# A change to a kernel

A Trainium2 kernel in raw Bass. Each change is traced through the code before it is run; then its result is given, and at the end why.

## The inputs

From the reference program:

~~~python
D_MODEL = 1024
BATCH = 1
SEQ = 512
DEPTH = 2
HEAD_DIM = 64
HEADS_A = 8
VDIM_A = 2 * HEAD_DIM
WIDTH_A = HEADS_A * VDIM_A
DILATED_GROUPS = ((128, 1), (512, 4), (2048, 16))
N_GROUPS_B = 3
HEADS_PER_GROUP_B = 4
HEADS_B = N_GROUPS_B * HEADS_PER_GROUP_B
WIDTH_B = HEADS_PER_GROUP_B * HEAD_DIM
D_FF = 4 * D_MODEL
ROPE_THETA = 500000.0
ROT_FRACTION = 4
Q_BLOCK = 128
EPS = 1e-6
NEG_INF = -1e30
Q_A_COLS = HEADS_A * 2 * HEAD_DIM
K_A_COLS = HEADS_A * 2 * HEAD_DIM
V_A_COLS = HEADS_A * VDIM_A
QKV_B_COLS = HEADS_B * HEAD_DIM
GATE_COLS = 2 * D_MODEL
IN_COLS = Q_A_COLS + K_A_COLS + V_A_COLS + 3 * QKV_B_COLS + GATE_COLS
IN_SPLITS = (
    Q_A_COLS,
    Q_A_COLS + K_A_COLS,
    Q_A_COLS + K_A_COLS + V_A_COLS,
    Q_A_COLS + K_A_COLS + V_A_COLS + QKV_B_COLS,
    Q_A_COLS + K_A_COLS + V_A_COLS + 2 * QKV_B_COLS,
    Q_A_COLS + K_A_COLS + V_A_COLS + 3 * QKV_B_COLS,
)
DEPTH_2 = 1
GRID_W = 64
CTX_LEN = 256
N_MOD = 6
MLA_HEADS = 4
MLA_NOPE = 128
def setup_inputs(seed=0):
    out = dict(first_inputs(seed))
    for name, value in second_inputs(seed + 1).items():
        if name != "x":
            out[name + "_2"] = value
    return out
def setup_inputs(seed=0):
    import zlib
    import numpy as np
    out = dict(_drawn_inputs(seed))
    spreads = {}
    factors = {'norm_mix_g': 8.0,
     'norm_mlp_g': 2.691,
     'qk_gain_a': 8.0,
     'lambda_a': 8.0,
     'subln_g_a': 8.0,
     'qk_gain_b': 8.0,
     'gate_bias': 8.0,
     'ctx_2': 6.885,
     'c_ctx_2': 3.566,
     'b_ada_2': 8.0,
     'g_norm1_2': 32.764,
     'g_cq_2': 47.748,
     'w_uq_2': 4.277,
     'g_ckv_2': 56.733,
     'g_qn_2': 42.21,
     'g_kn_2': 45.189,
     'conv_qk_2': 21.878,
     'b_igate_2': 64.0,
     'b_fgate_2': 4.682,
     'g_mlstm_2': 64.0,
     'g_norm2_2': 64.0}
    for name, (base, spread) in spreads.items():
        noise = np.random.default_rng([zlib.crc32(name.encode()), seed]).standard_normal(out[name].shape)
        drawn = base * np.exp(spread * noise) if base else spread * noise
        out[name] = __import__('jax').numpy.asarray(drawn.astype(out[name].dtype))
    for name, factor in factors.items():
        out[name] = (out[name] * factor).astype(out[name].dtype)
    return out
~~~

## The kernel

This version passes the check below. Parts that the changes do not touch are left out, as marked.

~~~python
from contextlib import ExitStack, contextmanager
import numpy as np
import concourse.bass as bass
from concourse import mybir
F32 = mybir.dt.float32
F32R = mybir.dt.float32r
I32 = mybir.dt.int32
U32 = mybir.dt.uint32
BF16 = mybir.dt.bfloat16
ACT = mybir.ActivationFunctionType
ALU = mybir.AluOpType
X = mybir.AxisListType.X
# ... lines 13 to 21 left out
HEADS_A = 8
# ... lines 23 to 80 left out
def bank(ps, i, n=BANK):
# ... lines 82 to 92 left out
A_FIRST, B_FIRST = 24, 88
A_STEPS, B_STEPS = HEADS_A * TB, 4 * TB
# ... lines 95 to 183 left out
def mix_stage(nc, M, V, E, d, layer, norm):
    s = V.small
    names = ([f"raw_here{n}" for n in range(RAWS)] +
             ["hi_done", "lo_dve", "lo_pool", "tile_used", "unit_done", "freed_even", "freed_odd", "squared", "summed",
              "rooted", "roped", "qk_turned", "turned", "o_turned", "ob_turned", "turned_back", "scored", "peaked", "exped",
              "weighed", "valued", "o_taken", "o_squared", "o_ms", "o_rooted", "o_normed", "z_ready", "b_taken", "ob_high",
# ... lines 190 to 192 left out
    with stage(nc, *names) as (block, *sems):
        raw_here = sems[:RAWS]
        (hi_done, lo_dve, lo_pool, tile_used, unit_done, freed_even, freed_odd, squared, summed,
         rooted, roped, qk_turned, turned, o_turned, ob_turned, turned_back, scored, peaked, exped,
         weighed, valued, o_taken, o_squared, o_ms, o_rooted, o_normed, z_ready, b_taken, ob_high,
# ... lines 198 to 248 left out
            sp.wait_ge(mixed, KB)
            for j in range(4):
                sp.dma_start(E.tiles[:, j], d["w_up"][layer * FB + j]).then_inc(next_here[j], 16)
        @block.gpsimd
        def _(pool):
            for i in LATE:
                n = width(i)
                pool.wait_ge(hi_done, i + 1)
                pool.tensor_tensor(V.w[:, LO, i % SLOTS_W, 0:n], V.raw[:, i % RAWS, 0:n], V.w[:, HI, i % SLOTS_W, 0:n],
                                   ALU.subtract).then_inc(lo_pool, 1)
            add_squares(pool, squares, total, sq_made, sq_added)
        @block.tensor
        def _(pe):
            back = 0
            qk_back = {}
            def group(u, k):
                kind, _, _, b = unit_kind(u)
                if k == 0 and u >= 6:
                    pe.wait_ge(freed[u % 2], u // 2 if u >= 10 else u // 2 - 1 if u >= 8 else 1)
                if kind == "G":
                    i = u
                    if k == 0:
                        pe.wait_ge(*lo_count(i))
                    for n, (x, y) in enumerate(PASSES):
                        last = pe.matmul(proj(u), V.w[:, x, i % SLOTS_W, k * P:(k + 1) * P], M.H[:, y, k],
                                         start=k + n == 0, stop=k == KB - 1 and n == 2)
                else:
                    i = u // 4 * 4 + k // 2
                    if b == 0 and k % 2 == 0:
                        pe.wait_ge(*lo_count(i))
                    n_cols = width(i) // 2
                    for n, (x, y) in enumerate(PASSES):
                        last = pe.matmul(proj(u, n_cols), M.H[:, x, k, b * P:(b + 1) * P],
                                         V.w[:, y, i % SLOTS_W, k % 2 * n_cols:(k % 2 + 1) * n_cols],
                                         start=k + n == 0, stop=k == KB - 1 and n == 2)
                    if b == 3 and k % 2 == 1 and k < KB - 1:
                        last.then_inc(tile_used, 1)
                if k == KB - 1:
                    last.then_inc(unit_done, 1)
            def a_scores(n):
                h, b = a_step(n)
                if n >= 2:
                    pe.wait_ge(exped, 2 * (n - 1))
                if n % 16 == 0:
                    pe.wait_ge(turned_back, qk_back[12 * (n // 16) + 7])
                q, k = V.aq[n // 16], V.ak[n // 16]
                for c in range(2):
                    last = pe.matmul(bank(M.ps, 2 + 2 * (n % 2) + c), q[c * 64:(c + 1) * 64, h % 4, b * P:(b + 1) * P],
                                     k[c * 64:(c + 1) * 64, h % 4, :], start=True, stop=True)
                last.then_inc(scored, 1)
            def b_scores(n):
                pair, hh, b = b_step(n)
                rows = slice(hh * 64, hh * 64 + 64)
                o = (2 + 2 * (n % 2)) * BANK
                if n >= 2:
                    pe.wait_ge(peaked, A_STEPS + n - 1)
                else:
                    pe.wait_ge(exped, 2 * A_STEPS)
                if n % 8 == 0:
                    pe.wait_ge(turned_back, qk_back[24 + 12 * pair + 7])
                q, k = V.bq[pair], V.bk[pair]
                pe.matmul(M.ps[:, o:o + T], q[rows, 0, b * P:(b + 1) * P], k[rows, 0, :], start=True, stop=True)
                for g in (1, 2):
                    last = pe.matmul(M.ps[:, o + T + (g - 1) * P:o + T + g * P], q[rows, g, b * P:(b + 1) * P],
                                     k[rows, g, b * P:(b + 1) * P], start=True, stop=True)
                last.then_inc(scored, 1)
            def a_turns(n):
                pe.wait_ge(weighed, n + 1)
                for c in range(TB):
                    last = pe.transpose(M.ps[:, SIX + c * P:SIX + (c + 1) * P], V.wa[:, n % 2, c * P:(c + 1) * P],
                                        M.ident[:, :])
                last.then_inc(turned, 1)
            def b_turns(n):
                pe.wait_ge(exped, 2 * A_STEPS + n + 1)
                pe.wait_ge(o_taken, A_STEPS)
                if n:
                    pe.wait_ge(b_taken, n)
                for c in range(6):
                    last = pe.transpose(M.ps[:, SIX + c * P:SIX + (c + 1) * P], V.pb[:, n % 2, c * P:(c + 1) * P],
                                        M.ident[:, :])
                last.then_inc(turned, 1)
            def a_values(n):
                h, b = a_step(n)
                if n >= 4:
                    pe.wait_ge(o_taken, n - 3)
                if n % 16 == 0:
                    pe.wait_ge(freed_even, (12 * (n // 16) + 12) // 2)
                    pe.wait_ge(freed_odd, (12 * (n // 16) + 12) // 2)
                for c in range(TB):
                    last = pe.matmul(M.ps[:, SEVEN + b * P:SEVEN + (b + 1) * P], V.waT[:, n % 2, c * P:(c + 1) * P],
                                     V.av[n // 16][:, c, h % 4 * P:(h % 4 + 1) * P], start=c == 0, stop=c == TB - 1)
                last.then_inc(valued, 1)
            def b_values(n):
                pair, hh, b = b_step(n)
                if n % 8 == 0:
                    pe.wait_ge(freed_even, (24 + 12 * pair + 12) // 2)
                    pe.wait_ge(freed_odd, (24 + 12 * pair + 12) // 2)
                o = SEVEN + 256 + n % 4 * 64
                for c in range(6):
                    g, kb = (0, c) if c < TB else (c - TB + 1, b)
                    last = pe.matmul(M.ps[:, o:o + 64], V.pbT[:, n % 2, c * P:(c + 1) * P],
                                     V.bv[pair][:, kb, g * P + hh * 64:g * P + hh * 64 + 64], start=c == 0, stop=c == 5)
                last.then_inc(valued, 1)
            pe.matmul(M.ps[:, SIX:SIX + 2], M.ones[:, :], M.lam[:, :], start=True, stop=True).then_inc(lam_summed, 1)
            for j in range(HALVES):
                first = A_FIRST if j < B_FIRST else B_FIRST
                n, odd = divmod(j - first, 2)
                in_a, in_b = A_FIRST <= j < B_FIRST, B_FIRST <= j < B_FIRST + 2 * B_STEPS
                if in_a and not odd:
                    if n == 0:
                        a_scores(0)
                    if n + 1 < A_STEPS:
                        a_scores(n + 1)
                if in_b and not odd:
                    if n == 0:
                        b_scores(0)
                    if n + 1 < B_STEPS:
                        b_scores(n + 1)
                if j < OPENING:
                    pe.wait_ge(h_ready, j + 1)
                    for b in range(TB):
                        group(b, j)
                else:
                    for kg in range(groups_until(j), groups_until(j + 1)):
                        group(kg // KB, kg % KB)
                if (in_a or in_b) and not odd:
                    if back:
                        pe.wait_ge(turned_back, back)
                    if in_b and 10 <= n:
                        pe.wait_ge(ob_low, 1)
                    if in_a:
                        a_turns(n)
                    else:
                        b_turns(n)
                    back += 1
                if (in_a or in_b) and odd:
                    pe.wait_ge(turned_back, back)
                    if in_a:
                        a_values(n)
                    else:
                        b_values(n)
                for u in turned_after(j):
                    kind = unit_kind(u)[0]
                    if back:
                        pe.wait_ge(turned_back, back)
                    if in_b and n >= 10:
                        pe.wait_ge(ob_low, 1)
                    pe.wait_ge(roped, qk_count(u) + 1)
                    for c in range(4 if kind == "A" else 3):
                        last = pe.transpose(M.ps[:, SIX + c * P:SIX + (c + 1) * P],
                                            V.qn[:, qk_count(u) % 2, c * P:(c + 1) * P], M.ident[:, :])
                    last.then_inc(qk_turned, 1)
                    back += 1
                    qk_back[u] = back
                if j % 2 == 1:
                    if j >= A_FIRST + 11 and (j - A_FIRST - 11) % 8 == 0 and (j - A_FIRST - 11) // 8 < HEADS_A:
                        h = (j - A_FIRST - 11) // 8
                        pe.wait_ge(turned_back, back)
                        pe.wait_ge(o_normed, h + 1)
                        for c in range(TB):
                            last = pe.transpose(M.ps[:, SIX + c * P:SIX + (c + 1) * P], V.o[:, h % 2, c, :], M.ident[:, :])
                        last.then_inc(o_turned, 1)
                        back += 1
                    if j in (B_FIRST + 19, B_FIRST + 35):
                        pair = (j - B_FIRST - 19) // 16
                        pe.wait_ge(turned_back, back)
                        pe.wait_ge(b_taken, 8 * pair + 8)
                        for c in range(TB):
# ... lines 417 to 457 left out
        def _(act):
# ... lines 459 to 532 left out
                for c in range(2):
                    at = h % 2 * 8 + b * 2 + c
                    act.activation(V.pa[:, n % 2, c], bank(M.ps, 2 + 2 * (n % 2) + c), ACT.Exp,
                                   bias=s["peak_a"][:, n % 2 * 2 + c:n % 2 * 2 + c + 1],
                                   accum_out=s["za"][:, at:at + 1]).then_inc(exped, 1)
            def b_exp(n):
                act.wait_ge(peaked, A_STEPS + n + 1)
                if n >= 2:
                    act.wait_ge(turned, A_STEPS + n - 1)
                    act.wait_ge(z_ready, n - 1)
                else:
                    act.wait_ge(weighed, A_STEPS)
                    act.wait_ge(turned, A_STEPS)
                act.activation(V.pb[:, n % 2], V.sb[:, n % 2], ACT.Exp, bias=s["peak_b"][:, n % 2:n % 2 + 1], scale=-1.0,
                               accum_out=s["zb"][:, n % 2:n % 2 + 1]).then_inc(exped, 1)
            def a_back(n):
                act.wait_ge(turned, n + 1)
                if n >= 2:
                    act.wait_ge(valued, n - 1)
                act.copy(V.waT[:, n % 2], bank(M.ps, 6)).then_inc(turned_back, 1)
            def b_back(n):
                act.wait_ge(turned, A_STEPS + n + 1)
                act.wait_ge(valued, A_STEPS + n - 1 if n >= 2 else A_STEPS)
                act.copy(V.pbT[:, n % 2], M.ps[:, SIX:SIX + W_B]).then_inc(turned_back, 1)
            def a_post(n):
                h, b = a_step(n)
                act.wait_ge(o_taken, n + 1)
                step(act.activation(s["sq_o"][:, :], V.o[:, h % 2, b, :], ACT.Square,
                                    accum_out=s["ssq_o"][:, h % 2 * 4 + b:h % 2 * 4 + b + 1]))
                if b == TB - 1:
                    act.sem_inc(o_squared, 1)
            def head_root(h):
                act.wait_ge(o_ms, h + 1)
                if h:
                    act.wait_ge(o_rooted, h)
                    act.wait_ge(o_normed, h)
                step(act.activation(s["ln_o"][:, :], s["ms"][:, 0:4], ACT.Ln, bias=M.eps[:, 0:1], scale=1.0 / 128))
                act.activation(s["rs_o"][:, :], s["ln_o"][:, :], ACT.Exp, scale=-0.5).then_inc(o_rooted, 1)
            def b_post(n):
                pair, hh, b = b_step(n)
                act.wait_ge(valued, A_STEPS + n + 1)
                act.wait_ge(z_ready, n + 1)
                if n % 8 == 0:
                    act.wait_ge(o_turned, HEADS_A - 1 + pair)
                o = SEVEN + 256 + n % 4 * 64
                act.activation(V.o[:, pair, b, hh * 64:hh * 64 + 64], M.ps[:, o:o + 64], ACT.Identity,
                               scale=s["rzb"][:, n % 2:n % 2 + 1]).then_inc(b_taken, 1)
            high(0)
            high(1)
            for k in range(KB):
                entry_high(act, M, V.norm, shift_col, k, h_scaled, h_high)
                if k in (1, 3, 5):
                    high(2 + k // 2)
            act.wait_ge(lam_summed, 1)
            act.activation(M.lam[:, :], M.ps[:, SIX:SIX + 2], ACT.Exp).then_inc(lam_exped, 1)
            for j in range(HALVES + 1):
                first = A_FIRST if j <= B_FIRST else B_FIRST
                n, odd = divmod(j - first, 2)
                in_a, in_b = A_FIRST <= j < B_FIRST, B_FIRST <= j < B_FIRST + 2 * B_STEPS
                if j >= 20:
                    for u in back_before(j):
                        unit_back(u)
                if not odd:
                    if j >= A_FIRST + 12 and (j - A_FIRST - 12) % 8 == 0 and (j - A_FIRST - 12) // 8 < HEADS_A:
                        h = (j - A_FIRST - 12) // 8
                        act.wait_ge(o_turned, h + 1)
                        act.activation(V.oa[:, h], bank(M.ps, 6), ACT.Identity,
                                       scale=M.subln[:, 0:1]).then_inc(turned_back, 1)
                    if j in (B_FIRST + 20, B_FIRST + 36):
                        pair = (j - B_FIRST - 20) // 16
                        act.wait_ge(ob_turned, pair + 1)
                        act.copy(V.ob[:, HI, pair], bank(M.ps, 6)).then_inc(ob_high, 1)
                for u in chained(j):
                    unit_first(u)
                if j < 20:
                    for u in back_before(j):
                        unit_back(u)
                if not odd:
                    if in_a:
                        if n == 0:
# ... lines 613 to 618 stand in the diff
                            b_exp(0)
                        if m + 1 < B_STEPS:
                            b_exp(m + 1)
                    if A_FIRST < j <= B_FIRST:
                        a_post((j - A_FIRST) // 2 - 1)
                    if B_FIRST < j <= B_FIRST + 2 * B_STEPS:
                        b_post((j - B_FIRST) // 2 - 1)
                for u in chained(j):
                    unit_root(u)
# ... lines 628 to 635 stand in the diff
                    head_root((j - A_FIRST - 9) // 8)
            for m in range(KB):
                act.wait_ge(freed[m % 2], (GATE_UNIT + m) // 2 + 1)
                step(act.activation(V.gate[m], V.gate[m], ACT.Sigmoid))
                act.sem_inc(opened, 1)
            act.wait_ge(unit_done, WB_UNIT)
            for k in range(KB):
                act.copy(M.H[:, HI, k], V.oa[:, k]).then_inc(oa_high, 1)
            high(WB_TILE + SLOTS_W)
            for m in range(KB, 2 * KB):
                act.wait_ge(freed[m % 2], (GATE_UNIT + m) // 2 + 1)
                step(act.activation(V.gate[m], V.gate[m], ACT.Sigmoid))
                act.sem_inc(opened, 1)
            high(WB_TILE + 1 + SLOTS_W)
            for m in range(KB):
                high(WA_TILE + SLOTS_W + m)
                act.wait_ge(mixed, m + 1)
                act.copy(V.y[HI][:, m], V.qn[:, m % 2]).then_inc(y_high, 1)
            for i in range(WA_TILE + SLOTS_W + KB, TILES):
                high(i)
                square(i - WA_TILE - SLOTS_W - KB)
            for m in range(TILES - WA_TILE - SLOTS_W - KB, KB):
                if m < 7:
                    high_next(m - 3)
                square(m)
        @block.vector
        def _(dve):
            step = Steps(dve, dve_done)
            def low(i):
                if i in LATE:
                    return
                n = width(i)
                dve.wait_ge(hi_done, i + 1)
                dve.tensor_tensor(V.w[:, LO, i % SLOTS_W, 0:n], V.raw[:, i % RAWS, 0:n], V.w[:, HI, i % SLOTS_W, 0:n],
                                  ALU.subtract).then_inc(lo_dve, 1)
            def unit_sum(u):
                if not is_qk(u):
                    return
                heads = 8 if unit_kind(u)[0] == "A" else 6
                ssq, _ = slot(u)
                dve.wait_ge(squared, qk_count(u) + 1)
                dve.tensor_reduce(ssq[:, 0:heads], V.sq[:, 0:heads * 64].rearrange("p (h d) -> p h d", d=64), X,
                                  ALU.add).then_inc(summed, 1)
            def unit_rope(u):
                if not is_qk(u):
                    return
                kind, part, which, b = unit_kind(u)
                heads = 8 if kind == "A" else 6
                table = which if kind == "A" else 2 + which
                at = qk_count(u)
                ssq, rs = slot(u)
                ssq, rs = ssq[:, 0:heads], rs[:, 0:heads]
                dve.wait_ge(rooted, at + 1)
                refine(step, dve, rs, ssq, 1.0 / 64, s["work"][:, 0:heads])
                if at >= 2:
                    dve.wait_ge(qk_turned, at - 1)
                q = V.qn[:, at % 2, 0:heads * 64].rearrange("p (h d) -> p h d", d=64)
                dve.tensor_tensor(q, proj(u, heads * 64).rearrange("p (h d) -> p h d", d=64),
                                  rs.unsqueeze(2).broadcast_to([P, heads, 64]), ALU.mult).then_inc(freed[u % 2], 1)
                dve.wait_ge(freed[u % 2], u // 2 + 1)
                if at:
                    dve.wait_ge(roped, at)
                cc = M.CC[:, table, b].unsqueeze(1).broadcast_to([P, heads, 16])
                ss = M.SS[:, table, b]
                t1 = s["t1"][:, 0:heads * 16].rearrange("p (h d) -> p h d", d=16)
                t2 = s["t2"][:, 0:heads * 16].rearrange("p (h d) -> p h d", d=16)
                step(dve.tensor_tensor(t1, q[:, :, 0:16], cc, ALU.mult))
                for x in range(2):
                    step(dve.tensor_tensor(t2[:, :, x * 8:x * 8 + 8], q[:, :, 8 - x * 8:16 - x * 8],
                                           ss[:, x * 8:x * 8 + 8].unsqueeze(1).broadcast_to([P, heads, 8]), ALU.mult))
                dve.tensor_tensor(q[:, :, 0:16], t1, t2, ALU.add).then_inc(roped, 1)
            def a_peak(n):
                dve.wait_ge(scored, n + 1)
                if n >= 2:
                    dve.wait_ge(exped, 2 * (n - 1))
                src = M.ps[:, (2 + 2 * (n % 2)) * BANK:(4 + 2 * (n % 2)) * BANK]
                dve.tensor_reduce(s["peak_a"][:, n % 2 * 2:n % 2 * 2 + 2], src.rearrange("p (c k) -> p c k", c=2), X,
                                  ALU.max, negate=True).then_inc(peaked, 1)
            def b_peak(n):
                dve.wait_ge(scored, A_STEPS + n + 1)
# ... lines 716 to 738 left out
                if n >= 2:
                    dve.wait_ge(b_taken, n - 1)
                dve.reciprocal(s["rzb"][:, n % 2:n % 2 + 1], s["zb"][:, n % 2:n % 2 + 1]).then_inc(z_ready, 1)
            def a_take(n):
                h, b = a_step(n)
                dve.wait_ge(valued, n + 1)
                if n >= 8 and b == 0:
                    dve.wait_ge(o_turned, h - 1)
                dve.tensor_copy(V.o[:, h % 2, b, :], M.ps[:, SEVEN + b * P:SEVEN + (b + 1) * P]).then_inc(o_taken, 1)
            def head_mean(h):
                z0 = s["za"][:, h % 2 * 8:h % 2 * 8 + 8].rearrange("p (b c) -> p b c", c=2)[:, :, 0]
                dve.wait_ge(o_squared, h + 1)
                step(dve.reciprocal(s["rz0"][:, :], z0))
                step(dve.tensor_tensor(s["ms"][:, 0:4], s["ssq_o"][:, h % 2 * 4:h % 2 * 4 + 4], s["rz0"][:, :], ALU.mult))
                dve.tensor_tensor(s["ms"][:, 0:4], s["ms"][:, 0:4], s["rz0"][:, :], ALU.mult).then_inc(o_ms, 1)
            def head_norm(h):
                dve.wait_ge(o_rooted, h + 1)
                refine(step, dve, s["rs_o"][:, :], s["ms"][:, 0:4], 1.0 / 128, s["work_o"][:, :])
                step(dve.tensor_tensor(s["rs_o"][:, :], s["rs_o"][:, :], s["rz0"][:, :], ALU.mult))
                dve.tensor_tensor(V.o[:, h % 2], V.o[:, h % 2], s["rs_o"][:, :].unsqueeze(2).broadcast_to([P, TB, P]),
                                  ALU.mult).then_inc(o_normed, 1)
            def late_sum(n):
                if n == 0:
                    dve.wait_ge(M.late_here[1], 16)
                dve.wait_ge(M.late_here[0], 16 * (n + 1))
                dve.tensor_tensor_reduce(V.late[:, :], V.late[:, :], V.late_row[:, :], 1.0, 0.0, ALU.mult,
                                         ALU.add, accum_out=M.mod[:, SOON + n, 0:1]).then_inc(late_used, 1)
                if n == late_sums - 1:
                    dve.wait_ge(late_used, late_sums)
                    at, wide = COLS["ada_b"]
                    step(dve.tensor_tensor(M.mod[:, SOON:wide, 0], M.mod[:, SOON:wide, 0], M.cols[:, at + SOON:at + wide],
                                           ALU.add))
            def low_next(j):
                dve.wait_ge(next_high, j + 1)
                dve.tensor_tensor(E.v[:, LO, j], E.tiles[:, j], E.v[:, HI, j], ALU.subtract).then_inc(next_low, 1)
            step(dve.scalar_tensor_tensor(M.gs[:, :], scale_col, 1.0, g_col, ALU.add, ALU.mult))
            entry_rows(dve, step, M, V.norm, sums, shift_col, root, h_scaled, h_plain, h_high, h_ready)
            dve.wait_ge(lam_exped, 1)
            step(dve.tensor_tensor(M.nlam[:, :], M.lam[:, 1:2], M.lam[:, 0:1], ALU.subtract))
            at, wide = COLS["lam_init"]
            step(dve.tensor_tensor(M.nlam[:, :], M.nlam[:, :], M.cols[:, at:at + 1], ALU.subtract))
            done = 0
            for j in range(HALVES + 1):
                odd = j % 2
                in_a, in_b = A_FIRST <= j < B_FIRST, B_FIRST <= j < B_FIRST + 2 * B_STEPS
                n = (j - (A_FIRST if in_a else B_FIRST)) // 2
                if not odd:
                    if A_FIRST < j <= B_FIRST:
                        a_take((j - A_FIRST) // 2 - 1)
                    if in_a:
                        if n == 0:
                            a_peak(0)
                        if n + 1 < A_STEPS:
                            a_peak(n + 1)
                        if n == 0:
                            a_weigh(0)
                    if in_b:
                        if n == 0:
                            b_peak(0)
                        if n + 1 < B_STEPS:
                            b_peak(n + 1)
                        if n == 0:
                            b_inverse(0)
                else:
                    if in_a and n + 1 < A_STEPS:
                        a_weigh(n + 1)
                    if in_b and n + 1 < B_STEPS:
                        b_inverse(n + 1)
                for u in chained(j):
                    unit_sum(u)
                for i in due(j):
                    low(i)
                if odd and j < 20 and done < late_sums:
                    late_sum(done)
                    done += 1
                for u in chained(j):
                    unit_rope(u)
                if j in (B_FIRST + 20, B_FIRST + 36):
                    pair = (j - B_FIRST - 20) // 16
                    dve.wait_ge(ob_high, pair + 1)
# ... lines 819 to 826 stand in the diff
            for m in range(KB):
                u = WB_UNIT + m
                dve.wait_ge(unit_done, u + 1)
                dve.wait_ge(opened, m + 1)
                dve.tensor_tensor(V.gate[m], V.gate[m], proj(u), ALU.mult).then_inc(freed[u % 2], 1)
                dve.wait_ge(oa_high, m + 1)
                dve.tensor_tensor(M.H[:, LO, m], V.oa[:, m], M.H[:, HI, m], ALU.subtract).then_inc(oa_low, 1)
            low(WB_TILE + SLOTS_W)
            low(WB_TILE + 1 + SLOTS_W)
            for m in range(KB):
                u = WA_UNIT + m
                low(WA_TILE + SLOTS_W + m)
                dve.wait_ge(unit_done, u + 1)
                dve.wait_ge(opened, KB + m + 1)
                dve.tensor_tensor(V.gate[KB + m], V.gate[KB + m], proj(u), ALU.mult).then_inc(freed[u % 2], 1)
                dve.wait_ge(freed[u % 2], u // 2 + 1)
                if m >= 2:
                    dve.wait_ge(y_ready, m - 1)
                elif m == 0:
                    dve.wait_ge(qk_turned, qk_count(GATE_UNIT))
                dve.tensor_tensor(V.qn[:, m % 2], V.gate[KB + m], V.gate[m], ALU.add).then_inc(mixed, 1)
                dve.wait_ge(y_high, m + 1)
                dve.tensor_tensor(V.y[LO][:, m], V.qn[:, m % 2], V.y[HI][:, m], ALU.subtract).then_inc(y_ready, 1)
            for m in range(KB):
                u = OUT_UNIT + m
                dve.wait_ge(unit_done, u + 1)
                dve.scalar_tensor_tensor(M.x[:, m], proj(u), M.mod[:, 2 * KB + m, 0:1], M.x[:, m], ALU.mult,
                                         ALU.add).then_inc(freed[u % 2], 1)
                if WA_TILE + SLOTS_W + KB + m < TILES:
                    low(WA_TILE + SLOTS_W + KB + m)
                elif m < 7:
                    low_next(m - 3)
def add_squares(pool, squares, total, sq_made, sq_added, tiles=range(1, KB - 1)):
    for m in tiles:
        pool.wait_ge(sq_made, m + 1)
        if m > 1:
            pool.wait_ge(sq_added, m - 1)
        pool.tensor_tensor(total, squares[0] if m == 1 else total, squares[m % 3], ALU.add).then_inc(sq_added, 1)
def sum_squares(pe, M, out, squares, total, sq_made, sq_added):
    pe.wait_ge(sq_added, KB - 2)
    pe.matmul(out, M.ones[:, :], total, start=True, stop=False)
    pe.wait_ge(sq_made, KB)
    pe.matmul(out, M.ones[:, :], squares[(KB - 1) % 3], start=False, stop=True)
def entry_places(nc, name, base, offset):
    def at(part, start, *shape):
        return nc.alloc_sbuf_tensor_at(f"{name}_{part}", [P, *shape], F32, offset=base + 1024 * (offset + start))
    N = Named()
    N.ln, N.rstd, N.work = at("ln", 0, T), at("rstd", 2, T), at("work", 4, T)
    N.tmp, N.raw = at("tmp", 6, 2, T), at("raw", 10, 2, T)
    return N
def entry_root(act, step, M, N, sums, root):
    step(act.activation(N.ln[:, :], sums, ACT.Ln, bias=M.eps[:, 0:1], scale=1.0 / D))
    act.activation(N.rstd[:, :], N.ln[:, :], ACT.Exp, scale=-0.5).then_inc(root, 1)
def entry_high(act, M, N, shift_col, k, scaled, h_high):
    act.wait_ge(scaled, k + 1)
    act.activation(M.H[:, HI, k], N.tmp[:, k % 2], ACT.Identity, bias=shift_col[:, k:k + 1],
                   scale=M.gs[:, k:k + 1]).then_inc(h_high, 1)
def entry_rows(dve, step, M, N, sums, shift_col, root, scaled, plain, h_high, h_ready):
    def scale(k):
        if k >= 2:
            dve.wait_ge(h_high, k - 1)
            dve.wait_ge(plain, k - 1)
        dve.tensor_tensor(N.tmp[:, k % 2], M.x[:, k], N.rstd[:, :], ALU.mult).then_inc(scaled, 1)
    dve.wait_ge(root, 1)
    refine(step, dve, N.rstd[:, :], sums, 1.0 / D, N.work[:, :])
    scale(0)
    for k in range(KB):
        dve.wait_ge(scaled, k + 1)
        if k >= 2:
            dve.wait_ge(h_ready, k - 1)
        dve.tensor_scalar(N.raw[:, k % 2], N.tmp[:, k % 2], M.gs[:, k:k + 1], shift_col[:, k:k + 1], ALU.mult,
                          ALU.add).then_inc(plain, 1)
        if k + 1 < KB:
            scale(k + 1)
        dve.wait_ge(plain, k + 1)
        dve.wait_ge(h_high, k + 1)
        dve.tensor_tensor(M.H[:, LO, k], N.raw[:, k % 2], M.H[:, HI, k], ALU.subtract).then_inc(h_ready, 1)
def layer_params(dve, step, M, col, layer):
    lam = col("lam")
    step(dve.tensor_tensor(M.lam[:, 0:1], lam[:, 0:1], lam[:, 1:2], ALU.mult))
# ... lines 907 to 2886 left out
def build(nc, d, out):
    with ExitStack() as ctx:
# ... lines 2889 to 2891 left out
        M.ps = ctx.enter_context(nc.psum_tensor("ps", [P, 8 * BANK], F32))
        M.side_here = [[ctx.enter_context(nc.semaphore(f"side_here{layer}_{j}")) for j in range(5)]
                       for layer in range(2)]
        M.kept = [ctx.enter_context(nc.semaphore(f"kept_{n}")) for n in ("even", "odd")]
# ... lines 2896 to 3059 left out
~~~

## The check

Each version is built for the chip and then run in the instruction-level simulator with its race detector on. The run must end, and the outputs must be finite and agree with the reference within bounds. A version can fail by a data race, a semaphore race, a deadlock, NaN or inf, wrong values, a read of memory that it has not written, or a refusal by the build. The simulator fills memory that was never written with NaN and refuses most reads of bytes that still belong to an earlier tile.

## Change 1, to the kernel above

~~~diff
--- before.py
+++ after.py
@@ -613,6 +613,7 @@
                             a_exp(0)
                         if n + 1 < A_STEPS:
                             a_exp(n + 1)
+                        a_back(n)
                     if in_b:
                         m = (j - B_FIRST) // 2
                         if m == 0:
@@ -628,8 +629,6 @@
                 for i in due(j):
                     high(i)
                 if not odd:
-                    if in_a:
-                        a_back(n)
                     if in_b:
                         b_back((j - B_FIRST) // 2)
                 elif j > A_FIRST + 8 and (j - A_FIRST - 9) % 8 == 0 and (j - A_FIRST - 9) // 8 < HEADS_A:
@@ -819,8 +818,8 @@
                     dve.tensor_tensor(V.ob[:, LO, pair], bank(M.ps, 6), V.ob[:, HI, pair], ALU.subtract).then_inc(ob_low, 1)
                 if not odd and j > A_FIRST and (j - A_FIRST - 8) % 8 == 0 and 0 <= (j - A_FIRST - 8) // 8 < HEADS_A:
                     head_mean((j - A_FIRST - 8) // 8)
-                if odd and j > A_FIRST + 8 and (j - A_FIRST - 9) % 8 == 0 and (j - A_FIRST - 9) // 8 < HEADS_A:
-                    head_norm((j - A_FIRST - 9) // 8)
+                if not odd and j > A_FIRST + 9 and (j - A_FIRST - 10) % 8 == 0 and (j - A_FIRST - 10) // 8 < HEADS_A:
+                    head_norm((j - A_FIRST - 10) // 8)
                 if odd and j >= 20 and done < late_sums:
                     late_sum(done)
                     done += 1
~~~

### Trace

1. The diff, hunk by hunk.
 - ACT, even `j`: `a_back(n)` is added after the two `a_exp` calls. It reads PSUM bank 6, writes `V.waT[:, n % 2]`, waits on `turned` and `valued`, and increments `turned_back`.
 - ACT, even `j`: the old `a_back(n)` after `high(i)` goes. `b_back` stays.
 - DVE: `head_norm(h)` moves from odd `j = A_FIRST + 9 + 8h` to even `j = A_FIRST + 10 + 8h`. It touches `rs_o`, `ms`, `work_o`, `rz0`, `V.o[:, h % 2]`, `o_rooted` and `o_normed`.

2. Does `turned_back` still count bank 6 evacuations in PE order? PE at even `j` does `a_turns(n)`, then `turned_after(j)`; head transposes come at odd `j`. In ACT the calls that `a_back` now overtakes are `a_post`, `unit_root` and `high`. The first increments `o_squared`. The bodies of the other two are left out, but their consumers wait on `rooted` and `hi_done`. `unit_back` (for `j >= 20`), the `V.oa` copy and the `V.ob` copy still stand ahead of it. At `j = 36` the order remains `V.oa[:, 0]`, then `a_back(6)`, matching PE at 35 and 36. Counts keep their meaning.

3. Is the earlier `waT` write safe? `act.wait_ge(turned, n + 1)` covers the transposes, and for `n >= 2` `act.wait_ge(valued, n - 1)` covers the last reader of that half. Trip n=0 needs no reader wait. Trip n=16 waits 17 and 15, where value 15 means `a_values(14)` has finished with slot 0. Trip n=31 waits 32 and 30. PE reads after `pe.wait_ge(turned_back, back)`, and bank 6 is rewritten only after the same kind of wait. The addresses are closed by these waits.

4. Can the earlier wait form a cycle through attention? At `j = 24`, PE runs `a_scores(0)`, `a_scores(1)`, its groups, then `a_turns(0)` behind `weighed >= 1`. DVE runs both peaks and `a_weigh(0)` before its chained work; ACT has issued both exponentials before `a_back(0)`. At n=6 (`j = 36`), `a_scores(7)` needs `exped >= 12`, already issued, and `a_weigh(6)` belongs to DVE at `j = 35`. At n=31 no `a_exp(32)` exists. The body of `a_weigh` is left out, but nothing that it is shown to feed has moved after its ACT producer.

5. Can it form a cycle through projections? PE runs the groups of `j` before `a_turns(n)`, and those may wait on `freed` or `lo_count`. ACT now gives `unit_root` and `high` of the same `j` only after `a_back(n)`. If a group at even `j` needed a product of `chained(j)` or `due(j)`, ACT and PE would wait on each other. `groups_until`, `chained` and `due` are left out.
 The visible part: four units take the opening, and first-pair A needs units 0 to 11 about when `j` reaches 24. That fits roughly four groups per half, unit u over halves 2u and 2u+1. On that pace unit u+2 starts at 2u+4, two halves after unit u ends at 2u+1, leaving room for its chain. Highs 0 to 4 run before the loop, which points to lookahead for tiles. This is a pace estimate, not a proof; the risk stays open but small.

6. Does any consumer of `turned_back` rely on the skipped work? `head_mean` waits `o_squared`, `unit_rope` waits `rooted`, `low` waits `hi_done`. Each names its own event, so the removed program order carried no needed dependency among printed lines.

7. Is `head_norm` still in time? For h=0, ACT `head_root(0)` is at 33, DVE `head_norm(0)` at the end of 34, PE transposes at 35 behind `o_normed >= 1`, ACT copies at 36. For h=3 the halves are 57, 58, 59, 60. For h=7 they are 89, 90, 91, 92; `j = 90` lies inside the loop because `j` 124 is tested there too. The condition `j > A_FIRST + 9` admits h=0.

8. Does the delay expose a buffer? At `j = 34`, `a_take(4)` writes `V.o[:, 1]`, while `head_norm(0)` scales `V.o[:, 0]`. `head_mean(1)`, the next writer of `rz0` and `ms`, comes at `j = 40`. `head_root(1)` at 41 waits `o_normed >= 1` before `rs_o`. The takes reach `head_norm` through `o_taken`, `o_squared`, `o_ms` and `o_rooted`; this matters because the Trainium skill's VectorE page says DRAIN does not make a same-engine read-after-write safe. For h=7, `b_post(0)` writes half 0 after `o_turned >= 7`, and pair 1 waits for 8. Closed.

9. Weighing: data, counts and the head chain close. The riskiest new access is ACT's earlier read of bank 6, closed by `act.wait_ge(turned, n + 1)`. The remaining danger is a deadlock through the hidden schedule of step 5, which the visible pace speaks against. The forecast is a pass.

Verdict before the run: it passes the check (chance of passing: 82 in 100).

### Result

The version failed with a data race.

~~~text
PsumBankConflict: PSUM bank conflict (core 0): PE WRITE(ps) and the earlier DVE READ(ps) both use PSUM bank 7, partitions 0-31, and nothing orders them: the earlier instruction is DVE instruction #660 and engine PE is only synchronized with DVE instructions through #659.
Prior Instruction I-6527 : DVE TensorCopy wait:S[valued]>=31 out=[dt.float32@mix_o_357_set+768:[[1024, 128], [1, 128]]] in=[dt.float32@ps_set+3840:[[4096, 128], [1, 128]]]  update:S[o_taken]++1
Current Instruction I-2276 :  PE Matmult wait:S[o_taken]>=28 out=[dt.float32@ps_set+3968:[[4096, 128], [1, 128]]] in=[dt.float32@mix_av1_335_set+384:[[2048, 128], [1, 128]], dt.float32@mix_waT_351_set+512:[[1024, 128], [1, 128]]] start_tensor_calc=True stop_tensor_calc=False tile_size=(128, 128) tile_position=(0, 0) 
~~~

## Trying a fix

The DVE line is `a_take(30)` (`valued` >= 31, source 3840). The PE line is `a_values(31)` (`o_taken` >= 28, destination 3968). The columns differ, but both use bank 7. The wait `n - 3` covers only `a_take(27)`. Before the change, `a_post(30)`, which waits for `o_taken` 31, preceded `a_back(31)` on ACT, and `turned_back` carried that order to PE. Moving `a_back` ahead of `a_post` cut it. For smaller n, `a_exp(n + 1)` still precedes `a_back(n)` and likely waits for `a_peak(n + 1)`, issued after `a_take(n - 1)`; n=31 has no `a_exp(32)`. PE must wait for the previous take, so the wait belongs in `a_values`, where it leaves the moved `a_back` alone. In the B part, `b_post` still precedes `b_back`, and `b_turns` waits for `o_taken` 32.

~~~diff
--- before.py
+++ after.py
@@ -330,6 +330,6 @@
             def a_values(n):
                 h, b = a_step(n)
-                if n >= 4:
-                    pe.wait_ge(o_taken, n - 3)
+                if n:
+                    pe.wait_ge(o_taken, n)
                 if n % 16 == 0:
                     pe.wait_ge(freed_even, (12 * (n // 16) + 12) // 2)
~~~

Before each `a_values(n)` the wait for n takes covers `a_take(n - 1)`, so no DVE read of bank 7 stays open; at n=31 it asks for 31. The next increment needs `valued` n + 1, hence comes after the wait. The old `a_post` order demanded the same takes, so no new cycle is expected. What remains is a second order that the moved `a_back` dropped in a left-out body, which seems unlikely. Chance of passing: 90 in 100.

The patched version passed the check.

The run confirms that the wait in `a_values` removes the bank 7 conflict and lets the check finish; it does not test the reading of the left-out `a_exp` wait, and the patched version was not run on a chip. The patch cures the fault and keeps every moved line. It gives up no overlap that the passing kernel had. "covers only `a_take(27)`" should read takes 0 to 27.

## Why change 1 failed

The deciding rule is the one on the Trainium skill's PSUM page: two engines must be kept apart by bank and quadrant, disjoint columns included. The wait for `n - 3` protected only the reuse of the same columns. Before the change, the order for the whole bank was carried from `a_post` to PE through `turned_back`. On a chip, the hardware error and wrong reads would spoil a run whenever the two accesses overlap; how often that happens is not run.

The trace in hindsight. Step 6 went wrong: "the removed program order carried no needed dependency among printed lines." It tested each skipped call by the consumers of its own increments, and did not ask which waits inside `a_post` had been passed on to PE through `turned_back`. Step 2 had listed `a_post` among the overtaken calls.

No step visited bank 7. Step 3 closed "The addresses" for `waT` and bank 6 only. Step 9's claim that the data close is false for bank 7, and a deadlock was not the only danger left.

The printed lines sufficed to find the lost order: on that path the only printed wait for `o_taken >= n` was in `a_post(n - 1)`. Step 4 noted "At n=31 no `a_exp(32)` exists" but used it only for deadlock; it marks the trip where the remaining cover ends.

Step 5's possible deadlock did not occur in the patched version, which differs from the failing one only in the wait in `a_values`.

To carry over. When a call that increments a semaphore is moved ahead of another on the same engine, list the waits inside the overtaken call and ask which other engine relied on them through that increment. For PSUM, test two accesses by different engines by bank and quadrant, whatever their columns, and also at the last trip, where guarded calls such as `a_exp(n + 1)` drop out.
